# A change to a kernel

A Trainium2 kernel in Tile. Each change is traced through the code before it is run; then its result is given, and at the end why.

## The inputs

From the reference program:

~~~python
D_MODEL = 1024
BATCH = 1
SEQ = 512
DEPTH = 1
HEAD_DIM = 64
Q_BLOCK = 128
A_HEADS = 4
A_PATTERNS = ((128, 1), (512, 4), (2048, 16))
A_GROUPS = 3
A_WIDTH = A_HEADS * HEAD_DIM
B_HEADS = 4
B_WIDTH = B_HEADS * HEAD_DIM
IDX_HEADS = 4
IDX_DIM = 64
TOPK_MAX = 256
C_HEADS = 4
C_WIDTH = C_HEADS * HEAD_DIM
C_LORA_W = 32
C_LORA_A = 32
C_LORA_G = 64
C_LORA_V = 16
C_IN = 3 * C_WIDTH + C_LORA_W + C_LORA_A + C_LORA_G
C_GN_EPS = 64e-5
D_HEADS = 4
D_INNER = D_HEADS * HEAD_DIM
D_GROUPS = 2
D_STATE = 64
D_CONV = 4
D_CHUNK = 128
D_XBC = D_INNER + 2 * D_GROUPS * D_STATE
D_NORM_EPS = 1e-5
N_BRANCH = 4
BRANCH_WIDTH = 256
N_EXPERT_GROUPS = 4
EXPERTS_PER_GROUP = 8
N_EXPERTS = N_EXPERT_GROUPS * EXPERTS_PER_GROUP
TOP_K_EXPERTS = 2
D_EXPERT = 512
MOE_BLOCK = 128
LN_EPS = 1e-5
DEEPNORM_ALPHA = (2 * DEPTH) ** 0.25
DEEPNORM_BETA = (8 * DEPTH) ** -0.25
IN_WIDTH = sum(size for _, size in IN_SEGMENTS)
_first_inputs = first_inputs
_narrow_inputs = first_inputs
def setup_inputs(seed=0):
    out = dict(first_inputs(seed))
    for name, value in second_inputs(seed + 1).items():
        if name != "x":
            out[name + "_2"] = value
    return out
def setup_inputs(seed=0):
    import zlib
    import numpy as np
    out = dict(_drawn_inputs(seed))
    spreads = {}
    factors = {'ctx_2': 8.0,
     'c_ctx_2': 5.579,
     'b_ada_2': 8.0,
     'g_attn_2': 8.0,
     'w_in_2': 3.884,
     'g_qa_2': 8.0,
     'w_uq_2': 8.0,
     'g_kva_2': 8.0,
     'w_ukv_2': 6.491,
     'g_mla_q_2': 8.0,
     'g_mla_k_2': 8.0,
     'g_na_q_2': 8.0,
     'g_na_k_2': 8.0,
     'rpb_2': 8.0,
     'w_mla_o_2': 6.539,
     'w_na_o_2': 4.628,
     'w_out_2': 3.965,
     'g_mlp_2': 6.758}
    for name, (base, spread) in spreads.items():
        noise = np.random.default_rng([zlib.crc32(name.encode()), seed]).standard_normal(out[name].shape)
        drawn = base * np.exp(spread * noise) if base else spread * noise
        out[name] = jnp.asarray(drawn.astype(out[name].dtype))
    for name, factor in factors.items():
        out[name] = (out[name] * factor).astype(out[name].dtype)
    return out
~~~

## The kernel

This version passes the check below. Parts that the changes do not touch are left out, as marked.

~~~python
import math
from contextlib import ExitStack
import numpy as np
import concourse.bass as bass
import concourse.tile as tile
from concourse import mybir
F32 = mybir.dt.float32
F32R = mybir.dt.float32r
I32 = mybir.dt.int32
U32 = mybir.dt.uint32
AF = mybir.ActivationFunctionType
OP = mybir.AluOpType
AX = mybir.AxisListType
D = 1024
T = 512
# ... lines 16 to 19 left out
def ap_of(t, offset, dims):
    return bass.AP(tensor=t.tensor, offset=t.offset + offset, ap=[list(d) for d in dims])
def make_consts():
# ... lines 23 to 47 left out
    t = np.arange(T)
    c["reset"] = np.broadcast_to((t % 64 != 0).astype(np.float32), (P, T)).copy()
# ... lines 50 to 76 left out
def pack_pv(I):
    col = lambda v: np.asarray(v).reshape(-1, 128).T
# ... lines 79 to 87 left out
def pack_pv2(I):
    out = []
    for l in range(2):
        col = lambda n: np.asarray(I[n])[l].reshape(-1, 128).T
# ... lines 92 to 96 left out
def pack_rope_gains(I):
    out = []
    for l in range(2):
        row = []
        for n in ("g_mla_q_2", "g_mla_k_2"):
            g = np.asarray(I[n])[l][64:96]
            row += [g, g[_SWAP]]
        out.append(np.concatenate(row))
# ... lines 105 to 121 left out
def rope_tables():
    f = (np.float32(10000.0) ** (-np.arange(8, dtype=np.float32) / np.float32(8))).astype(np.float32)
    p = np.arange(T).reshape(4, 128)
    ar = (p % 8).astype(np.float32)[:, :, None] * f
    ac = (p // 8).astype(np.float32)[:, :, None] * f
    C = np.concatenate([np.cos(ar), np.cos(ar), np.cos(ac), np.cos(ac)], 2)
# ... lines 128 to 133 stand in the diff
        nc = self.nc
        self.uid = 0
# ... lines 136 to 144 left out
        self.pp = es.enter_context(self.tc.tile_pool(name=self.nm("ps"), bufs=1, space=bass.MemoryType.PSUM))
    def nm(self, s):
        self.uid += 1
        return f"{s}_{self.uid}"
    def ps(self, tag="mm", shape=(128, 512)):
        b = self.ps_bufs[tag]
        return self.pp.tile(list(shape), F32, name=self.nm("p" + tag), tag=tag, bufs=b)
    def mm(self, out, lhsT, rhs, start, stop):
        self.nc.tensor.matmul(out, lhsT, rhs, start=start, stop=stop)
    def load_w(self, src2d, n0, n, kc=None, k0=0):
        if kc is None:
            kc = src2d.shape[0] // 128
        raw = self.wp.tile([128, kc, n], F32, name=self.nm("wr"), tag="wr", bufs=self.wr_bufs)
        self.nc.sync.dma_start(raw, src2d[k0:k0 + kc * 128, n0:n0 + n].rearrange("(c p) n -> p c n", p=128))
        return raw
    def split_w(self, raw, eng="sv"):
        kc, n = raw.shape[1], raw.shape[2]
        hi = self.wp.tile([128, kc, n], F32R, name=self.nm("wh"), tag="wh", bufs=self.wh_bufs)
        lo = self.wp.tile([128, kc, n], F32R, name=self.nm("wl"), tag="wl", bufs=self.wh_bufs)
# ... lines 164 to 169 left out
    def weights(self, src2d, n0, n, kc=None, k0=0):
        return self.split_w(self.load_w(src2d, n0, n, kc, k0))
# ... lines 172 to 178 left out
    def form_b(self, out, w, c0, m, x, kcs, tok):
        n = len(kcs)
        for i, k in enumerate(kcs):
            self.mm3(out, (w[0][:, i, c0:c0 + m], w[1][:, i, c0:c0 + m]),
                     (x[0][:, k, tok], x[1][:, k, tok]), i == 0, i == n - 1)
    def form_a(self, out, x, kcs, tok, w, c0, m):
        n = len(kcs)
        for i, k in enumerate(kcs):
# ... lines 187 to 191 left out
    def t512(self, dt=F32, shape=(128, 512)):
        return self.tpool.tile(list(shape), dt, name=self.nm("t"), tag="t512", bufs=self.t_bufs)
    def t1024(self, shape=(128, 1024), dt=F32):
        return self.tpool.tile(list(shape), dt, name=self.nm("t"), tag="t1024", bufs=self.t2_bufs)
    def small(self, shape, dt=F32, bufs=6):
        w = int(np.prod(shape[1:]))
        tag = "s8" if w <= 8 else "s32" if w <= 32 else "s128"
        return self.tpool.tile(list(shape), dt, name=self.nm("s"), tag=tag, bufs={"s8": 24, "s32": 12, "s128": 6}[tag])
    def block1_load(self, bp):
        nc, A = self.nc, self.A
# ... lines 202 to 204 left out
        w = sum(n for _, n in _PV)
# ... lines 206 to 211 left out
    def block1_xt(self, bp):
        nc, A = self.nc, self.A
        xh = bp.tile([128, 8, T], F32R, name="xth")
        xl = bp.tile([128, 8, T], F32R, name="xtl")
        xn = [self.t1024() for _ in range(4)]
# ... lines 217 to 224 left out
        self.win = A["w_in"][0]
    def proj_b(self, w, c0, m=128):
        p = self.ps()
        self.form_b(p[:m], w, c0, m, self.x, range(8), slice(0, T))
        return p
    def branch_c(self, ob):
        nc, pv, b = self.nc, self.pv, self.b
        V, S = nc.vector, nc.scalar
        lw = self.bp.tile([128, 256], F32, name="lora_w")
        nc.sync.dma_start(lw[0:32], self.A["c_w2"][0])
        nc.sync.dma_start(lw[32:64], self.A["c_a2"][0])
        nc.sync.dma_start(lw[64:128], self.A["c_g2"][0])
        def mixed(w, c0, j):
            p = self.proj_b(w, c0)
            raw = self.t512()
            S.copy(raw, p)
            d = self.t512()
            V.tensor_sub(d[:, 1:], raw[:, :T - 1], raw[:, 1:])
            V.tensor_scalar(d[:, 0:1], raw[:, 0:1], -1.0, None, op0=OP.mult)
            o = self.t512()
            V.scalar_tensor_tensor(o, d, pv["mu"][:, j:j + 1], raw, op0=OP.mult, op1=OP.add)
            return o
# ... lines 247 to 252 stand in the diff
        S.activation(act[64:128], lor[64:128], AF.Sigmoid)
        rkv = [[None] * 3 for _ in range(2)]
        for s in range(3):
# ... lines 256 to 263 stand in the diff
        cs = slice(128 * p, 128 * p + 128)
        col = lambda n: pv[n][:, p:p + 1]
        t512 = self.t512
        ch = lambda t: t.rearrange("p (c l) -> p c l", l=64)
        pu = self.ps("at")
        self.mm(pu, lw[0:32, cs], act[0:32], True, True)
        sg = t512()
        S.activation(sg, pu, AF.Sigmoid, bias=col("w0"))
        pa = self.ps("at")
        self.mm(pa, lw[32:64, cs], act[32:64], True, True)
        a = t512()
        S.activation(a, pa, AF.Sigmoid, bias=col("a0"))
        cum = t512()
        V.tensor_tensor_scan(cum, b["reset"], sg, 0.0, op0=OP.mult, op1=OP.add)
        W = t512()
        S.activation(W, cum, AF.Exp, scale=-EM05)
        Wi = t512()
        S.activation(Wi, cum, AF.Exp, scale=EM05)
        V.tensor_sub(sg, cum, sg)
        Wp = t512()
        S.activation(Wp, sg, AF.Exp, scale=-EM05)
        wr = t512()
# ... lines 286 to 291 stand in the diff
        S.activation(sq, kkr, AF.Square)
        pn = self.ps("at")
# ... lines 294 to 302 left out
        V.scalar_tensor_tensor(km, km, 1.0, k, op0=OP.add, op1=OP.mult)
# ... lines 304 to 308 left out
        Bh, Kh, BW, KW = t512(), t512(), t512(), t512()
        V.tensor_mul(Bh, bb, Wi)
# ... lines 311 to 316 stand in the diff
        self.mm(pb, b["blk1"], rkk, True, True)
        bonus = t512()
        V.tensor_mul(bonus, pb, v)
        units = [(h, c) for c in range(8) for h in range(2)]
        hs = lambda h: slice(64 * h, 64 * h + 64)
# ... lines 322 to 343 left out
        def prod(lhsT, rhs):
            p_ = p864()
# ... lines 346 to 352 stand in the diff
        GT, RB = GB[:, :, 0:64], GB[:, :, 64:128]
        T1, TT = t864(), t864()
        V.tensor_tensor(T1, pg, u8(b["lev1n"]), op=OP.mult)
        V.tensor_tensor(T1, T1, u8(b["id64"]), op=OP.add)
# ... lines 357 to 365 stand in the diff
                T2 = t864()
                V.tensor_add(T2, T1, E)
                T1 = T2
# ... lines 369 to 374 stand in the diff
            p_ = self.ps("at").rearrange("p (c x) -> p c x", x=128)
            for c in range(4 * half, 4 * half + 4):
                for h in range(2):
# ... lines 378 to 383 stand in the diff
        V.tensor_tensor(PT, u8(b["id64"]), ch(W)[:, :, 63:64].to_broadcast([128, 8, 64]), op=OP.mult)
        V.tensor_tensor(PT, PT, prod(M1, BWn), op=OP.add)
# ... lines 386 to 388 left out
            self.mm(ph[hs(h), c], KWn[hs(h), c], Vn[hs(h), c], False, True)
        H = t864()
# ... lines 391 to 396 stand in the diff
            sn = self.small([128, 64])
            V.tensor_add(sn, pc, H[:, c])
            St.append(sn)
        py = p864()
        for h, c in units:
            if c:
# ... lines 403 to 408 stand in the diff
        self.mm(pm, b["blk1"], Y, True, True)
        V.scalar_tensor_tensor(Y, pm, -1.0 / 64, Y, op0=OP.mult, op1=OP.add)
# ... lines 411 to 415 left out
        S.activation(rs, pvr, AF.Sqrt, scale=1.0 / 64, bias=self.eps[64e-5])
# ... lines 417 to 421 left out
        self.mm(pg2, lw[64:128, cs], act[64:128], True, True)
        V.tensor_tensor(Y, Y, pg2, op=OP.mult)
        ob(p, Y)
    def branch_d(self, ob):
        nc, pv, b = self.nc, self.pv, self.b
        V, S = nc.vector, nc.scalar
        t512 = self.t512
        sel = b["sel"].rearrange("p (a x) -> p a x", x=128)
        selh = b["selh"].rearrange("p (a x) -> p a x", x=128)
        w = self.weights(self.win, 5060, 4)
        pd = self.ps()
        self.form_b(pd[0:4], w, 0, 4, self.x, range(8), slice(0, T))
        dt = t512()
        u, e, q = t512(), t512(), t512()
        R = slice(0, 4)
        V.tensor_scalar(u[R], pd[R], pv["dtb"][R], None, op0=OP.add)
        V.tensor_scalar(e[R], u[R], -1.0, None, op0=OP.mult)
        V.tensor_tensor(e[R], u[R], e[R], op=OP.min)
        S.activation(e[R], e[R], AF.Exp)
        V.tensor_scalar(q[R], e[R], 1.0, None, op0=OP.add)
        S.activation(dt[R], q[R], AF.Ln)
        V.tensor_scalar(q[R], q[R], 1.0, None, op0=OP.subtract)
        z = t512()
        V.tensor_scalar(z[R], q[R], 0.0, None, op0=OP.is_equal)
# ... lines 446 to 450 left out
        V.scalar_tensor_tensor(dt[R], u[R], 0.0, q[R], op0=OP.max, op1=OP.add)
# ... lines 452 to 454 left out
        cs = t512()
        V.tensor_scalar(u[R], dt[R], al[R], None, op0=OP.mult)
# ... lines 457 to 462 stand in the diff
        tok = self.small([128, 4, 3, 4])
        pt = self.ps("tr")
        for c in range(4):
            for i, src in enumerate((dt, cs, ce)):
# ... lines 467 to 470 left out
        def conv(w, c0, j):
            p = self.proj_b(w, c0)
# ... lines 473 to 476 left out
            for k in (2, 1, 0):
                s = 3 - k
                V.scalar_tensor_tensor(o[:, s:], raw[:, :T - s], pv["cw"][:, 4 * k + j:4 * k + j + 1], o[:, s:],
                                       op0=OP.mult, op1=OP.add)
            r = t512()
            S.activation(r, o, AF.Silu)
            return r
# ... lines 484 to 490 stand in the diff
            p = self.proj_b(w, 128 * g)
            z_ = t512()
# ... lines 493 to 503 left out
        for g in range(2):
            xd, xe = t512(), t512()
            p = nat(xT[g])
            V.tensor_tensor(hv(xd), hv(p), tok[:, :, 0, 2 * g:2 * g + 2][:, :, :, None].to_broadcast([128, 4, 2, 64]), op=OP.mult)
# ... lines 508 to 513 stand in the diff
            G = slice(64 * g, 64 * g + 64)
            for c in range(4):
                k = slice(128 * c, 128 * c + 128)
# ... lines 517 to 521 left out
        for h in range(4):
            p = self.ps("at")
            self.mm(p, selh[R, h], cs[R], True, True)
            d = t512()
            v3 = lambda t: t.rearrange("p (c l) -> p c l", c=4)
            V.tensor_tensor(v3(d), v3(p), tok[:, :, 1, h:h + 1].to_broadcast([128, 4, 128]), op=OP.subtract)
            V.tensor_scalar(d, d, 0.0, None, op0=OP.min)
            V.tensor_tensor(v3(d), v3(d), b["triu"][:, None, :].to_broadcast([128, 4, 128]), op=OP.add)
# ... lines 530 to 535 stand in the diff
            self.mm(p, sel[R, a], cs[R], True, True)
            e_ = t512()
            S.activation(e_, p, AF.Exp)
# ... lines 539 to 543 left out
        for c in range(3):
            k = slice(128 * c, 128 * c + 128)
            p = self.ps("tr", (128, 128))
            for g in range(2):
                G = slice(64 * g, 64 * g + 64)
# ... lines 549 to 552 left out
            else:
                for a in range(2):
                    V.scalar_tensor_tensor(n[:, 64 * a:64 * a + 64], st[-1][:, 64 * a:64 * a + 64],
                                           Ed[a][:, 128 * c + 127:128 * c + 128], p[:, 64 * a:64 * a + 64],
# ... lines 557 to 562 stand in the diff
                k = slice(128 * c, 128 * c + 128)
                for a in range(2):
                    o_ = slice(64 * a, 64 * a + 64)
# ... lines 566 to 580 left out
            ob(g, y)
# ... lines 582 to 589 left out
    def attend(self, P, heads, nk, vals, out, q):
        kt = nk // 128
        per = 4 // kt
        for i0 in range(0, len(heads), per):
            hh = heads[i0:i0 + per]
            pt = self.ps("tr")
            for i, h in enumerate(hh):
# ... lines 597 to 602 left out
            for i, h in enumerate(hh):
# ... lines 604 to 607 left out
    def branch_a(self, ob):
        nc, b = self.nc, self.b
        V, S = nc.vector, nc.scalar
        sel = b["sel"].rearrange("p (a x) -> p a x", x=128)
        O, NM, L = [], [], []
        R = slice(0, 4)
        for g in range(3):
            qk = []
            for s in range(2):
                w = self.weights(self.win, 768 * s + 256 * g, 256)
                ts = []
                for p in range(2):
                    ps = self.proj_b(w, 128 * p)
                    t = self.t512()
                    if g == 0:
                        S.copy(t, ps)
                    else:
# ... lines 625 to 630 stand in the diff
            Vn = self.values_a(w, tiles)
# ... lines 632 to 637 stand in the diff
                sb = self.t1024((128, 4, 256))[:, :, :nk]
                q = slice(128 * n, 128 * n + 128)
                for par in range(2):
                    hs = slice(64 * par, 64 * par + 64)
# ... lines 642 to 665 left out
        V.tensor_tensor(lo[R], NM[0][R], NM[1][R], op=OP.min)
        V.tensor_tensor(lo[R], lo[R], NM[2][R], op=OP.min)
# ... lines 668 to 677 left out
        for p in range(2):
# ... lines 679 to 684 left out
            ob(p, O[0][p])
    def branch_b(self, ob):
        nc, b = self.nc, self.b
        V, S = nc.vector, nc.scalar
        iq = []
        w = self.weights(self.win, 3072, 256)
        for p in range(2):
# ... lines 692 to 697 stand in the diff
        nc.sync.dma_start(raw[:, :, 64:132], src)
        w = self.split_w(raw)
        ik = self.t512()
        S.copy(ik, self.proj_b(w, 0))
        iw = self.small([128, 4, 4])
        pw = self.ps("tr").rearrange("p (a x) -> p a x", a=4)
        for n in range(4):
            self.form_a(pw[:, n, 0:4], self.x, range(8), slice(128 * n, 128 * n + 128), w, 128, 4)
        V.tensor_copy(iw, pw[:, :, 0:4])
        qk = []
        for s in range(2):
            w = self.weights(self.win, 2304 + 256 * s, 256)
            ts = []
            for p in range(2):
                t = self.t512()
# ... lines 713 to 723 stand in the diff
            bias = self.t512()
            if n == 0:
                V.tensor_copy(bias[:, 0:128], b["tril"])
            else:
                sc = self.t512()
                for h in range(4):
                    hs = slice(64 * (h % 2), 64 * (h % 2) + 64)
# ... lines 731 to 738 left out
                V.tensor_add(sc[:, diag], sc[:, diag], b["tril"])
                m8 = self.small([128, 8])
# ... lines 741 to 746 stand in the diff
            for h in range(4):
                hs = slice(64 * (h % 2), 64 * (h % 2) + 64)
# ... lines 749 to 763 left out
        for p in range(2):
            ob(p, out[p])
    def row_bcast(self, pool, src, n, name):
# ... lines 767 to 791 stand in the diff
        for i in range(2):
            V.bn_stats(st[:, i], x[:, 512 * i:512 * i + 512])
# ... lines 794 to 799 left out
        V.tensor_scalar(out, x, rs, nm, op0=OP.mult, op1=OP.add)
        V.tensor_mul(out, out, g)
        V.tensor_add(out, out, b)
    def out_ln1(self, mh, ml, x1d, x1):
        nc, A = self.nc, self.A
        V = nc.vector
        xs = [self.t1024() for _ in range(4)]
        for t in range(4):
            nc.sync.dma_start(xs[t], A["x"][0, t * 128:(t + 1) * 128, :])
        for jj in range(4):
            w = self.weights(A["w_out"][0], 256 * jj, 256)
            for t in range(0, 4, 2):
                p = self.ps().rearrange("p (a x) -> p a x", a=2)
                for i in range(2):
                    self.form_a(p[:, i], (mh, ml), range(8), slice(128 * (t + i), 128 * (t + i) + 128), w, 0, 256)
                    cs = slice(256 * jj, 256 * jj + 256)
                    V.scalar_tensor_tensor(xs[t + i][:, cs], xs[t + i][:, cs], ALPHA, p[:, i], op0=OP.mult, op1=OP.add)
        g = self.t1024()
        nc.sync.dma_start(g, ap_of(A["ln1_g"], 0, [[0, 128], [1, D]]))
        b = self.t1024()
        nc.sync.dma_start(b, ap_of(A["ln1_b"], 0, [[0, 128], [1, D]]))
# ... lines 821 to 823 left out
    def routing(self, rp, x1, rt):
        nc, A = self.nc, self.A
        V, S = nc.vector, nc.scalar
        tl = lambda shape, name, dt=F32: rp.tile(list(shape), dt, name=name)
# ... lines 828 to 832 left out
        nc.sync.dma_start(br[:, 0:4], ap_of(A["r_group_b"], 0, [[0, 128], [1, 4]]))
        nc.sync.dma_start(br[:, 4:36], ap_of(A["r_expert_b"], 0, [[0, 128], [1, 32]]))
# ... lines 835 to 881 left out
        V.tensor_tensor(r4, r4, den.to_broadcast([128, 4, 2]), op=OP.mult)
        ek = tl([128, 4, 2], "ek")
        V.scalar_tensor_tensor(ek, gi[:, :, 0:1].to_broadcast([128, 4, 2]), 8.0, ei[:, :, 0:2], op0=OP.mult, op1=OP.add)
        oh = tl([128, 2, 4, 32], "oh")
        for k in range(2):
            V.tensor_tensor(oh[:, k], iota[:, None, 0:32].to_broadcast([128, 4, 32]),
                            ek[:, :, k:k + 1].to_broadcast([128, 4, 32]), op=OP.is_equal)
        oa = tl([128, 4, 32], "oa")
        V.tensor_add(oa, oh[:, 0], oh[:, 1])
# ... lines 891 to 900 left out
        for k in range(2):
            V.tensor_tensor(w[:, k], pf[:, :, 0:32], oh[:, k], op=OP.mult)
# ... lines 903 to 906 left out
        V.tensor_scalar(nov, cnt, 64.0, None, op0=OP.is_gt)
        V.tensor_scalar(dv, pos, 64.0, None, op0=OP.is_ge)
# ... lines 909 to 914 left out
        for k in range(2):
            V.tensor_tensor(w[:, k], ovs[:, None, :].to_broadcast([128, 4, 32]), oh[:, k], op=OP.mult)
# ... lines 917 to 919 left out
        V.tensor_scalar(isov, dv, 1.0, None, op0=OP.min)
        V.scalar_tensor_tensor(so, so, 31.0, dv, op0=OP.add, op1=OP.add)
        V.tensor_sub(so, so, ek)
        V.tensor_tensor(so, so, isov, op=OP.mult)
# ... lines 924 to 931 left out
        V.tensor_scalar(ge, dd, 0.0, None, op0=OP.is_ge)
        V.scalar_tensor_tensor(oc, dd, 1.0, ge, op0=OP.is_le, op1=OP.mult)
        V.tensor_tensor(dd, dd, oc, op=OP.mult)
        par, s128 = tl([128, 4, 2], "par"), tl([128, 4, 2], "s128")
        V.tensor_reduce(par, dd, axis=AX.X, op=OP.add)
        V.scalar_tensor_tensor(s128, par, 64.0, pm, op0=OP.mult, op1=OP.add)
# ... lines 938 to 976 left out
        V.tensor_tensor(b1, bc(ovs), bi, op=OP.is_le)
        V.tensor_tensor(b2, bc(ov), bi, op=OP.is_gt)
# ... lines 979 to 985 left out
    def experts(self, mp, idx, io, ie, x1d, yd):
        nc, A, tc = self.nc, self.A, self.tc
        V, S = nc.vector, nc.scalar
# ... lines 989 to 995 left out
        def ffn(xg, es_, rows, to):
# ... lines 997 to 1004 left out
            for name in ("e_gate", "e_up"):
                p = self.ps()
                for h in range(2):
                    w = [wtile(name, e, h) for e in es_]
                    for k in range(4):
                        for i in range(n):
                            o = slice(64 * i, 64 * i + 64)
                            self.mm(p[o], xt[:, 4 * h + k, o], w[i][:, k], h == 0 and k == 0, h == 1 and k == 3)
                pgu.append(p)
            s = mp.tile([128, 512], F32, name=self.nm("sg"), tag="s2", bufs=4)
# ... lines 1015 to 1021 left out
            py = [self.ps("at") for _ in range(2)]
            for h in range(2):
                w = [wtile("e_down", e, h) for e in es_]
                for f in range(2):
                    for half in range(2):
                        for i in range(n):
                            o = slice(64 * i, 64 * i + 64)
                            self.mm(py[half][o], ht[:, 2 * h + f, o], w[i][:, f, 512 * half:512 * half + 512],
                                    h == 0 and f == 0, h == 1 and f == 1)
            y = mp.tile([128, D], F32, name=self.nm("y"), tag="x4", bufs=6)
            for half in range(2):
                V.tensor_copy(y[:rows, 512 * half:512 * half + 512], py[half][:rows])
            nc.gpsimd.indirect_dma_start(out=yd, out_offset=bass.IndirectOffsetOnAxis(ap=to, axis=0),
                                         in_=y[:rows], in_offset=None, bounds_check=2 * T - 1, oob_is_err=False)
        for i in range(16):
            xg = mp.tile([128, D], F32, name=self.nm("xg"), tag="x4", bufs=6)
# ... lines 1038 to 1040 left out
            yield
        tab, eid = tc.dram_tile([64, 2, 16], I32, name="ovtab"), tc.dram_tile([1, 16], I32, name="oveid")
# ... lines 1043 to 1045 left out
        with tc.For_i(0, nb, 1) as b:
# ... lines 1047 to 1051 left out
            xg = mp.tile([64, D], F32, name=self.nm("xg"), tag="x4", bufs=6)
# ... lines 1053 to 1055 left out
    def combine(self, mp, rt, x1d, yd, x2):
        nc, A = self.nc, self.A
        V = nc.vector
        tl = lambda w, dt=F32: mp.tile([128, w], dt, name=self.nm("cb"), tag="x4" if w == D else f"cb{w}", bufs=6 if w == D else 4)
        g, b = tl(D), tl(D)
        nc.sync.dma_start(g, ap_of(A["ln2_g"], 0, [[0, 128], [1, D]]))
        nc.sync.dma_start(b, ap_of(A["ln2_b"], 0, [[0, 128], [1, D]]))
        for m in range(4):
# ... lines 1064 to 1069 left out
            for k in range(2):
                y = tl(D)
# ... lines 1072 to 1074 left out
    def block2_load(self, gp):
        nc, A = self.nc, self.A
        w = sum(n for _, n in _PV2)
# ... lines 1078 to 1087 left out
        self.gtd = self.tc.dram_tile([2, 2, 2, D], F32, name="gtd")
# ... lines 1089 to 1091 left out
    def ada(self, l):
        nc, A = self.nc, self.A
        V, S = nc.vector, nc.scalar
        wa = A["w_ada_2"][l]
        cv = self.cvec.rearrange("p (k v) -> p k v", v=2)
        for part in (1, 0, 2, 4, 3, 5):
            p = self.ps()
            for h in range(4):
                w = self.load_w(wa, D * part, D, kc=2, k0=256 * h)
                for i in range(2):
# ... lines 1102 to 1114 stand in the diff
                    self.tp(pt[:, 2 * k:2 * k + 2], row[0:2, 128 * k:128 * k + 128])
                j = 2 * (part // 3) + (1 - part % 3)
                dst = self.modc[:, l, :, j].rearrange("p v k -> p k v")
                src = pt[:, 0:16].rearrange("p (k v) -> p k v", v=2)
                if part % 3 == 1:
                    g = self.pv2[l]["ga" if part < 3 else "gm"]
                    V.scalar_tensor_tensor(dst, src, 1.0, g[:, :, None].to_broadcast([128, 8, 2]), op0=OP.add, op1=OP.mult)
                else:
                    V.tensor_copy(dst, src)
            yield
# ... lines 1125 to 1129 left out
    def norm_mod(self, xs, a, sh):
        V, S = self.nc.vector, self.nc.scalar
        nt = len(xs)
        xn = []
        for x in xs:
            y, ss = self.t1024(), self.small([128, 1])
            S.activation(y, x, AF.Square, accum_out=ss)
            r = self.rstd([128, 1], ss, D)
# ... lines 1138 to 1153 left out
    def fb(self, w, c0, x, nt, kcs=range(8), m=128):
        p = self.ps()
        n = len(kcs)
        for i, k in enumerate(kcs):
# ... lines 1158 to 1160 left out
    def fa(self, out, x, t, w, c0, m, kcs=range(8)):
        n = len(kcs)
        s = slice(128 * t, 128 * t + 128)
        for i, k in enumerate(kcs):
            X = (x[0][k // 2][:, k % 2, s], x[1][k // 2][:, k % 2, s])
            self.mm3(out, X, (w[0][:, i, c0:c0 + m], w[1][:, i, c0:c0 + m]), i == 0, i == n - 1)
    def lora(self, l, col, nch, gain, h, nt):
        V, S = self.nc.vector, self.nc.scalar
        N = 128 * nt
        hi, lo, sq = [], [], []
        for jj in range(nch // 2):
            w = self.weights(self.w2in[l], col + 256 * jj, 256)
            hi.append(self.t1024((128, 2, N), F32R))
            lo.append(self.t1024((128, 2, N), F32R))
            for i in range(2):
                p = self.fb(w, 128 * i, h, nt)
                g = gain[:, 2 * jj + i:2 * jj + i + 1]
# ... lines 1178 to 1197 left out
    def mla_qkv(self, l, h, nt, ctx, want_q):
        nc, A, V, S = self.nc, self.A, self.nc.vector, self.nc.scalar
        pv = self.pv2[l]
        rg = self.small([128, 4, 32])
        nc.sync.dma_start(rg, ap_of(A["ropeg"][l], 0, [[0, 128], [1, 128]]))
        hv = lambda t: t[:, 0:768].rearrange("p (h x) -> p h x", h=8)
        sw = lambda ap: ap.rearrange("p h (a s x) -> p h a s x", a=2, s=2)
        def rope_tab(t, k):
            if ctx:
                return None
            cg, sg = self.small([128, 1, 32]), self.small([128, 1, 32])
            V.tensor_tensor(cg[:, 0], self.rope[:, t, 0], rg[:, 2 * k], op=OP.mult)
            V.tensor_tensor(sg[:, 0], self.rope[:, t, 1], rg[:, 2 * k + 1], op=OP.mult)
            return cg, sg
        def rope(dst, src, tab, k, n):
# ... lines 1213 to 1215 left out
            cg, sg = tab
            a, b = self.t512()[:, 0:32 * n].rearrange("p (h x) -> p h x", h=n), self.t512()[:, 0:32 * n].rearrange("p (h x) -> p h x", h=n)
            V.tensor_tensor(a, src, cg.to_broadcast([128, n, 32]), op=OP.mult)
            for i in range(2):
                V.tensor_tensor(sw(b)[:, :, :, i], sw(src)[:, :, :, 1 - i],
                                sw(sg)[:, :, :, i].to_broadcast([128, n, 2, 8]), op=OP.mult)
            V.tensor_add(dst, a, b)
        Q = None
        if want_q:
            cq, rq = self.lora(l, 2048, 6, pv["gqa"], h, nt)
            mq = [self.t1024() for _ in range(nt)]
            for jj in range(3):
                w = self.weights(A["w_uq_2"][l], 256 * jj, 256)
                for t in range(nt):
                    p = self.ps()
                    self.fa(p[:, 0:256], cq, t, w, 0, 256, range(6))
                    S.activation(mq[t][:, 256 * jj:256 * jj + 256], p[:, 0:256], AF.Copy, scale=rq[:, t:t + 1])
            Q = [self.t1024((96, 2, 128 * nt)) for _ in range(4)]
# ... lines 1234 to 1244 left out
        wr = self.weights(self.w2in[l], 3072, 32)
# ... lines 1246 to 1252 left out
        w = self.split_w(self.load_w(A["w_ukv_2"][l], 0, D))
        K = [self.t1024((96, 1024 // (128 * nt), 128 * nt)) for _ in range(8 * 128 * nt // 1024)]
        Vt = [self.t512() for _ in range(nt)]
        per = 1024 // (128 * nt)
# ... lines 1257 to 1279 left out
    def na_qkv(self, l, h, nt, want_q):
        A, V, S = self.A, self.nc.vector, self.nc.scalar
        pv = self.pv2[l]
        N = 128 * nt
        out = []
        for s, g in ((0, "nq"), (1, "nk")):
# ... lines 1286 to 1288 left out
            tiles = [self.t1024((128, 2, N)) for _ in range(2)]
            for jj in range(2):
                w = self.weights(self.w2in[l], 3104 + 512 * s + 256 * jj, 256)
                for t in range(nt):
# ... lines 1293 to 1301 left out
                    self.heads_t(lambda i: xn[:, 128 * i:128 * i + 128], pv[g],
                                 lambda i: tiles[jj][:, :, 128 * t:128 * t + 128], 0, 2, 2)
            out.append(tiles)
        Vt = [self.t512() for _ in range(nt)]
        for jj in range(2):
            w = self.weights(self.w2in[l], 3104 + 1024 + 256 * jj, 256)
            for t in range(nt):
                p = self.ps()[:, 0:256]
                self.fa(p, h, t, w, 0, 256)
                S.copy(Vt[t][:, 256 * jj:256 * jj + 256], p)
# ... lines 1312 to 1331 left out
        V, S = self.nc.vector, self.nc.scalar
        l = self.small([128, 1])
        V.tensor_scalar(m, m, -scale, None, op0=OP.mult)
        S.activation(P, src, AF.Exp, scale=scale, bias=m, accum_out=l)
        V.reciprocal(l, l)
        V.tensor_scalar(P, P, l, None, op0=OP.mult)
    def mla_attention(self, Q, keys, vals, nt):
        V, S = self.nc.vector, self.nc.scalar
        nk = sum(n for _, n in keys)
        y = [self.t1024((128, 2, 128 * nt)) for _ in range(2)]
        for pr in range(4):
            for t in range(nt):
                Ps = []
                for h in (2 * pr, 2 * pr + 1):
                    p = self.ps("s", (128, 1024))
                    o = 0
                    for tiles, n in keys:
                        per = 1024 // n
                        k0 = 0
                        while k0 < n:
# ... lines 1352 to 1364 left out
    def na_attention(self, l, Q, K, Vt, Vs, Kc, Vc):
        nc, A, V, S = self.nc, self.A, self.nc.vector, self.nc.scalar
        y = [self.t1024((128, 2, T)) for _ in range(2)]
        for pr in range(4):
# ... lines 1369 to 1373 left out
            for t in range(4):
                Ps = []
                w0 = _WSTART[t]
                for i in range(2):
                    hs = slice(64 * i, 64 * i + 64)
# ... lines 1379 to 1393 left out
    def na_dense(self, Q, K, Vt, nt):
        V, S = self.nc.vector, self.nc.scalar
        nk = 128 * nt
        y = [self.t1024((128, 2, nk)) for _ in range(2)]
        for pr in range(4):
            for t in range(nt):
                Ps = []
                for i in range(2):
                    hs = slice(64 * i, 64 * i + 64)
# ... lines 1403 to 1419 left out
    def gate_rows(self, l, which, v):
        g = self.t1024()
        self.nc.sync.dma_start(g, ap_of(self.gtd[l, which, v], 0, [[0, 128], [1, D]]))
        return g
    def merge2(self, l, h, ys, xs, v):
        A, V, S = self.A, self.nc.vector, self.nc.scalar
        nt = len(xs)
        N = 128 * nt
# ... lines 1428 to 1430 left out
        for jj in range(4):
            mh.append(self.t1024((128, 2, N), F32R))
            ml.append(self.t1024((128, 2, N), F32R))
            acc = [None, None]
            for b in range(2):
                wg = self.weights(self.w2in[l], D * b + 256 * jj, 256)
                wy = self.weights(wo[b], 256 * jj, 256)
                for i in range(2):
                    sg = self.t512()[:, 0:N]
                    S.activation(sg, self.fb(wg, 128 * i, h, nt), AF.Sigmoid)
                    p = self.fb(wy, 128 * i, Y[b], nt, range(4))
                    V.tensor_tensor(sg, sg, p, op=OP.mult)
                    if b == 0:
                        acc[i] = sg
                    else:
                        V.tensor_add(sg, sg, acc[i])
                        self.split(mh[-1][:, i], ml[-1][:, i], sg)
        gt = self.gate_rows(l, 0, v)
        for jj in range(4):
            w = self.weights(A["w_out_2"][l], 256 * jj, 256)
            cs = slice(256 * jj, 256 * jj + 256)
            for t in range(nt):
# ... lines 1453 to 1455 left out
                V.tensor_tensor(u, p, gt[:, cs], op=OP.mult)
                V.tensor_add(xs[t][:, cs], xs[t][:, cs], u)
    def mlp(self, l, h, xs, v):
        A, V, S = self.A, self.nc.vector, self.nc.scalar
        nt = len(xs)
        N = 128 * nt
        acc = [self.t1024() for _ in range(nt)]
        for kb in range(4):
            hh, hl = [], []
            for jj in range(4):
                w = self.weights(A["w_ff1_2"][l], D * kb + 256 * jj, 256)
# ... lines 1467 to 1474 left out
            for jj in range(4):
                w = self.weights(A["w_ff2_2"][l], 256 * jj, 256, kc=8, k0=D * kb)
                cs = slice(256 * jj, 256 * jj + 256)
                for t in range(nt):
                    p = self.ps()[:, 0:256]
                    self.fa(p, (hh, hl), t, w, 0, 256)
                    if kb == 0:
                        S.copy(acc[t][:, cs], p)
                    else:
                        V.tensor_tensor(acc[t][:, cs], acc[t][:, cs], p, op=OP.add)
        gt = self.gate_rows(l, 1, v)
        for t in range(nt):
            V.tensor_mul(acc[t], acc[t], gt)
            V.tensor_add(xs[t], xs[t], acc[t])
    def context(self, kvd):
        nc, A = self.nc, self.A
        xs = [self.t1024() for _ in range(2)]
# ... lines 1492 to 1541 left out
    def kv_dram(self):
        out = []
        for l in range(2):
            d = {}
            for k, p, w in (("K", 96, 1024), ("V", 128, 512), ("NK", 128, 512), ("NV", 128, 512)):
                d[k] = [self.tc.dram_tile([p, w], F32, name=f"kv{k}{l}{i}") for i in range(2)]
            out.append(d)
        return out
def build(tc, A, out):
    nc = tc.nc
    with ExitStack() as es:
        k = Kernel(tc, A, es)
        gp = es.enter_context(tc.tile_pool(name="gp", bufs=1))
        k.block2_load(gp)
        k.w2in = A["w_in_2"]
        x1d = tc.dram_tile([T, D], F32, name="x1d")
# ... lines 1558 to 1567 stand in the diff
            with tc.tile_pool(name="xp1", bufs=1) as xp:
                k.block1_load(k.bp)
# ... lines 1570 to 1582 stand in the diff
                for j in range(8):
                    k.split(mh[:, j], ml[:, j], acc[j])
                x1 = [k.t1024() for _ in range(4)]
                k.out_ln1(mh, ml, x1d, x1)
        with ExitStack() as ph:
# ... lines 1588 to 1592 left out
            x1 = [rp.tile([128, D], F32, name=f"x1_{t}") for t in range(4)]
# ... lines 1594 to 1596 left out
            for _ in k.experts(mp, idx, io, ie, x1d, yd):
                pass
            x2 = [mp.tile([128, D], F32, name=f"x2_{t}") for t in range(4)]
# ... lines 1600 to 1602 left out
        with ExitStack() as ph:
            k.psum(ph, mm=2, tr=2, s=2)
            rp = ph.enter_context(tc.tile_pool(name="rope", bufs=1))
            k.rope = rp.tile([128, 4, 2, 32], F32, name="rope")
            nc.sync.dma_start(k.rope, A["rope"])
# ... lines 1608 to 1616 stand in the diff
                nc.sync.dma_start(xs[t], x2d[128 * t:128 * t + 128, :])
            for l in range(2):
# ... lines 1619 to 1622 left out
_DIRECT = ["x", "w_in", "c_w2", "c_a2", "c_g2", "w_branch", "w_out", "ln1_g", "ln1_b", "r_group", "r_group_b", "r_expert",
           "r_expert_b", "e_gate", "e_up", "e_down", "ln2_g", "ln2_b", "ctx_2", "w_ada_2", "b_ada_2", "w_in_2", "w_uq_2",
# ... lines 1625 to 1627 left out
def kernel(**inputs):
    import concourse.bacc as _bacc
    from concourse.bass_utils import run_bass_kernel_spmd as _run
# ... lines 1631 to 1639 left out
    out = nc.dram_tensor("out_0_dram", (1, T, D), F32, kind="ExternalOutput").ap()
# ... lines 1641 to 1644 left out
~~~

## The check

Each version is built for the chip and then run in the instruction-level simulator with its race detector on. The run must end, and the outputs must be finite and agree with the reference within bounds. A version can fail by a data race, a semaphore race, a deadlock, NaN or inf, wrong values, a read of memory that it has not written, or a refusal by the build. The simulator fills memory that was never written with NaN and refuses most reads of bytes that still belong to an earlier tile. Tile gives a tile its slot at its first write; tiles of one tag take their slots in the order in which the code first writes them, while other ready work may be reordered; a deadlock over slots is found when the kernel is built. The race detector takes semaphore waits and drains, with what follows from them, as order. Queue order serves between TensorE's matmuls and transposes, except in the row-tile case below; on another engine it does not order a compute instruction's write after an earlier compute instruction's read, whatever the distance. It also counts as data races, when nothing orders them, two engines on one PSUM bank and 32-partition quadrant, reads included; two matmuls from different row tiles of one tiling mode into one bank and quadrant; and two Pool instructions in which different Q7 cores both read or both write the same 16 partitions, the cores being counted from each operand's start partition. A wait on an engine's compute instruction covers its earlier compute instructions. Most reads of SBUF or PSUM bytes last written under another tensor's name are refused, padding included.

## Change 1, to the kernel above

~~~diff
--- before.py
+++ after.py
@@ -128,6 +128,27 @@
     S = np.concatenate([-np.sin(ar), np.sin(ar), -np.sin(ac), np.sin(ac)], 2)
     return np.ascontiguousarray(np.stack([C, S], 2).transpose(1, 0, 2, 3).astype(np.float32))
 ROPE = rope_tables()
+def run(g):
+    try:
+        while True:
+            next(g)
+    except StopIteration as e:
+        return e.value
+def weave(main, fill, k):
+    owed = 0.0
+    while True:
+        try:
+            next(main)
+        except StopIteration as e:
+            return e.value
+        owed += k
+        while owed >= 1:
+            owed -= 1
+            next(fill, None)
+        yield
+def chain(*gens):
+    for g in gens:
+        yield from g
 class Kernel:
     def __init__(self, tc, A, es):
         self.tc, self.nc, self.A, self.es = tc, tc.nc, A, es
@@ -247,6 +268,7 @@
         base = 3396
         w = self.weights(self.win, base + 768, 128)
         lor = mixed(w, 0, 6)
+        yield
         act = self.t512()
         S.activation(act[0:32], lor[0:32], AF.Tanh)
         V.tensor_copy(act[32:64], lor[32:64])
@@ -256,8 +278,8 @@
             w = self.weights(self.win, base + 256 * s, 256)
             for p in range(2):
                 rkv[p][s] = mixed(w, 128 * p, 2 * s + p)
-        for p in range(2):
-            self.branch_c_pair(p, *rkv[p], act, lw, ob)
+            yield
+        yield from weave(self.branch_c_pair(0, *rkv[0], act, lw, ob), self.branch_c_pair(1, *rkv[1], act, lw, ob), 1)
     def branch_c_pair(self, p, r, k, v, act, lw, ob):
         nc, pv, b = self.nc, self.pv, self.b
         V, S = nc.vector, nc.scalar
@@ -286,6 +308,7 @@
         V.tensor_sub(ch(wr), ch(cum)[:, :, 63:64].to_broadcast([128, 8, 64]), ch(cum))
         Wr = t512()
         S.activation(Wr, wr, AF.Exp, scale=-EM05)
+        yield
         kkr = t512()
         V.tensor_scalar(kkr, k, col("kk"), None, op0=OP.mult)
         sq = t512()
@@ -311,6 +334,7 @@
         V.tensor_mul(Kh, km, Wi)
         V.tensor_mul(BW, bb, Wr)
         V.tensor_mul(KW, km, Wr)
+        yield
         rkk = t512()
         V.scalar_tensor_tensor(rkk, r, col("rk"), km, op0=OP.mult, op1=OP.mult)
         pb = self.ps("at")
@@ -346,7 +370,9 @@
             for h, c in units:
                 self.mm(p_[hs(h), c], lhsT[hs(h), c], rhs[hs(h), c], True, True)
             return p_
+        yield
         GB, AK = ab(Bh), ab(Kh)
+        yield
         pg = prod(AR[:, 0], ch(Bh))
         u8 = lambda ap: ap[:, None, :].to_broadcast([128, 8, 64])
         lev = b["lev"].rearrange("p (a x) -> p a x", x=64)
@@ -357,9 +383,11 @@
         V.tensor_tensor(TT, GT, u8(lev[:, 0]), op=OP.mult)
         V.tensor_tensor(TT, TT, u8(b["id64"]), op=OP.add)
         for l in range(1, 6):
+            yield
             NT, P1 = t864(), t864()
             V.tensor_tensor(NT, GT, u8(lev[:, l]), op=OP.mult)
             S.copy(P1, prod(NT, T1))
+            yield
             ET = prod(P1, TT)
             if l < 5:
                 E = prod(TT, P1)
@@ -369,6 +397,7 @@
             TT2 = t864()
             V.tensor_add(TT2, TT, ET)
             TT = TT2
+        yield
         S.copy(X[:, :, 1, :], prod(AK[:, :, 0:64], Vn))
         M = self.t1024((128, 8, 128))
         for half in range(2):
@@ -378,6 +407,7 @@
                     self.mm(p_[hs(h), c - 4 * half], TT[hs(h), c], X[hs(h), c].rearrange("p a x -> p (a x)"), True, True)
             S.copy(M[:, 4 * half:4 * half + 4], p_)
         M1, M2 = M[:, :, 0:64], M[:, :, 64:128]
+        yield
         Q = t864()
         V.tensor_tensor(Q, prod(M1, RB), AR[:, 1], op=OP.add)
         PT = t864()
@@ -391,6 +421,7 @@
         S.copy(H, ph)
         St = [None, H[:, 0]]
         for c in range(1, 7):
+            yield
             pc = self.ps("tr", (128, 64))
             for h in range(2):
                 self.mm(pc[hs(h)], PT[hs(h), c], St[c][hs(h)], True, True)
@@ -403,6 +434,7 @@
                 self.mm(py[hs(h), c], St[c][hs(h)], Q[hs(h), c], True, False)
             self.mm(py[hs(h), c], M2[hs(h), c], RB[hs(h), c], c == 0, False)
             self.mm(py[hs(h), c], Vn[hs(h), c], AK[hs(h), c, 64:128], False, True)
+        yield
         Y = t512()
         S.copy(ch(Y), py)
         pm = self.ps("at")
@@ -457,6 +489,7 @@
         for c in range(4):
             k = slice(128 * c, 128 * c + 128)
             V.tensor_tensor_scan(cs[R, k], self.c["ones"][R], u[R, k], 0.0, op0=OP.mult, op1=OP.add)
+        yield
         ce = t512()
         c4 = lambda t: t[R].rearrange("p (c l) -> p c l", l=128)
         V.tensor_sub(c4(ce), c4(cs)[:, :, 127:128].to_broadcast([4, 4, 128]), c4(cs))
@@ -484,7 +517,9 @@
         w1 = self.weights(self.win, 4548, 256)
         w2 = self.weights(self.win, 4804, 256)
         xT = [conv(w1, 0, 0), conv(w1, 128, 1)]
+        yield
         bT, cT = conv(w2, 0, 2), conv(w2, 128, 3)
+        yield
         w = self.weights(self.win, 4292, 256)
         zs = []
         for g in range(2):
@@ -508,6 +543,7 @@
             V.tensor_tensor(hv(xe), hv(xd), dte[:, :, 2 * g:2 * g + 2][:, :, :, None].to_broadcast([128, 4, 2, 64]), op=OP.mult)
             Xd.append(xd)
             Xe.append(xe)
+        yield
         SC = []
         for g in range(2):
             p = self.ps("at")
@@ -530,6 +566,7 @@
             S.activation(d, d, AF.Exp)
             V.tensor_mul(d, d, SC[h // 2])
             MT.append(d)
+            yield
         Ct, Ed = [], []
         for a in range(2):
             p = self.ps("at")
@@ -557,6 +594,7 @@
                                            op0=OP.mult, op1=OP.add)
             st.append(n)
         for g in range(2):
+            yield
             G = slice(64 * g, 64 * g + 64)
             p, po = self.ps("at"), self.ps("at")
             for c in range(4):
@@ -625,6 +663,7 @@
                         S.copy(t.rearrange("p (r i) -> p i r", r=4), ps.rearrange("p (i r) -> p i r", r=4))
                     ts.append(t)
                 qk.append(ts)
+                yield
             qT, kT = qk
             w = self.weights(self.win, 1536 + 256 * g, 256)
             tiles = [slice(128 * i, 128 * i + 128) if g == 0 else slice(i, T, 4) for i in range(4)]
@@ -632,6 +671,7 @@
             og = [self.t512() for _ in range(2)]
             nm, l = self.t512(), self.t512()
             for n in range(4):
+                yield
                 k0 = max(0, n - 1) if g == 0 else n
                 nk = 128 * (n + 1 - k0)
                 mask = (b["tril"] if nk == 128 else b["band"]) if g == 0 else b["tril"] if g == 1 else b["res4"]
@@ -692,6 +732,7 @@
             t = self.t512()
             S.copy(t, self.proj_b(w, 128 * p))
             iq.append(t)
+        yield
         raw = self.wp.tile([128, 8, 132], F32, name=self.nm("wr"), tag="wr", bufs=self.wr_bufs)
         src = self.win[:, 3328:3396].rearrange("(c p) n -> p c n", p=128)
         nc.sync.dma_start(raw[:, :, 0:64], src[:, :, 0:64])
@@ -713,11 +754,13 @@
                 S.copy(t, self.proj_b(w, 128 * p))
                 ts.append(t)
             qk.append(ts)
+            yield
         qT, kT = qk
         w = self.weights(self.win, 2816, 256)
         Vn = self.values_a(w, [slice(128 * i, 128 * i + 128) for i in range(4)])
         out = [self.t512() for _ in range(2)]
         for n in range(4):
+            yield
             q = slice(128 * n, 128 * n + 128)
             nk = 128 * (n + 1)
             diag = slice(nk - 128, nk)
@@ -741,6 +784,8 @@
                 for i in range(16):
                     V.max(m8, sc[:, :nk])
                     V.match_replace(sc[:, :nk], m8, sc[:, :nk], MARK)
+                    if i % 4 == 3:
+                        yield
                 V.tensor_scalar(bias[:, :nk], sc[:, :nk], MARK, NEG, op0=OP.not_equal, op1=OP.mult)
             P = []
             ls, mx = self.small([128, 4]), self.small([128, 4])
@@ -767,25 +812,31 @@
         t = pool.tile([128, n], F32, name=name)
         self.nc.sync.dma_start(t, ap_of(src, 0, [[0, 128], [1, n]]))
         return t
-    def merge(self, o, n, acc, first):
+    def gates(self, n, gd):
+        for jj in range(4):
+            wg = self.weights(self.win, 5064 + D * n + 256 * jj, 256)
+            for h in range(2):
+                sg = self.t512()
+                self.nc.scalar.activation(sg, self.proj_b(wg, 128 * h), AF.Sigmoid)
+                self.nc.scalar.dma_start(gd[2 * jj + h], sg)
+                yield
+    def merge(self, o, n, gd, acc, first):
         nc = self.nc
-        V, S = nc.vector, nc.scalar
+        V = nc.vector
         oh, ol = self.t1024((128, 2, T), F32R), self.t1024((128, 2, T), F32R)
         self.split(oh, ol, o)
         wb = self.split_w(self.load_w(self.A["w_branch"][0, n], 0, D))
-        for jj in range(4):
-            wg = self.weights(self.win, 5064 + D * n + 256 * jj, 256)
-            for h in range(2):
-                j = 2 * jj + h
-                sg = self.t512()
-                S.activation(sg, self.proj_b(wg, 128 * h), AF.Sigmoid)
-                p = self.ps()
-                self.form_b(p, wb, 128 * j, 128, (oh, ol), range(2), slice(0, T))
-                if first:
-                    V.tensor_tensor(acc[j], sg, p, op=OP.mult)
-                else:
-                    V.tensor_tensor(sg, sg, p, op=OP.mult)
-                    V.tensor_add(acc[j], acc[j], sg)
+        for j in range(8):
+            sg = self.t512()
+            nc.sync.dma_start(sg, gd[j])
+            p = self.ps()
+            self.form_b(p, wb, 128 * j, 128, (oh, ol), range(2), slice(0, T))
+            if first:
+                V.tensor_tensor(acc[j], sg, p, op=OP.mult)
+            else:
+                V.tensor_tensor(sg, sg, p, op=OP.mult)
+                V.tensor_add(acc[j], acc[j], sg)
+        yield
     def layer_norm(self, x, g, b, out):
         V, S = self.nc.vector, self.nc.scalar
         st = self.small([128, 2, 6])
@@ -1102,13 +1153,15 @@
                     for q in range(4):
                         self.mm(p[32 * q:32 * q + 2, 0:256], cv[:, 2 * h + i], w[:, i, 256 * q:256 * q + 256],
                                 h == 0 and i == 0, h == 3 and i == 1)
-            row, ba = self.t1024(), self.t1024()
-            nc.sync.dma_start(ba[0:2], ap_of(A["b_ada_2"][l], D * part, [[0, 2], [1, D]]))
+                if h < 3:
+                    yield
+            row = self.t1024()
+            nc.sync.dma_start(row[0:2], ap_of(A["b_ada_2"][l], D * part, [[0, 2], [1, D]]))
             for q in range(4):
                 cs = slice(256 * q, 256 * q + 256)
-                V.tensor_tensor(row[0:2, cs], p[32 * q:32 * q + 2, 0:256], ba[0:2, cs], op=OP.add)
+                V.tensor_tensor(row[0:2, cs], row[0:2, cs], p[32 * q:32 * q + 2, 0:256], op=OP.add)
             if part in (2, 5):
-                nc.sync.dma_start(self.gtd[l, part // 3], row[0:2])
+                nc.gpsimd.dma_start(self.gtd[l, part // 3], row[0:2])
             else:
                 pt = self.ps("tr")
                 for k in range(8):
@@ -1558,10 +1611,11 @@
         x2d = tc.dram_tile([T, D], F32, name="x2d")
         yd = tc.dram_tile([2 * T, D], F32, name="yd")
         rt = tc.dram_tile([T, 2], F32, name="rt")
+        gd = [[tc.dram_tile([128, T], F32, name=f"gd{n}_{j}") for j in range(8)] for n in range(4)]
         kvd = k.kv_dram()
         with ExitStack() as ph:
             k.psum(ph, mm=3, tr=2, at=3)
-            k.wr_bufs, k.wh_bufs, k.t_bufs, k.t2_bufs = 3, 2, 24, 10
+            k.wr_bufs, k.wh_bufs, k.t_bufs, k.t2_bufs = 3, 2, 29, 12
             k.wp = ph.enter_context(tc.tile_pool(name="wp1", bufs=1))
             k.tpool = ph.enter_context(tc.tile_pool(name="tp1", bufs=1))
             k.bp = ph.enter_context(tc.tile_pool(name="bp1", bufs=1))
@@ -1570,13 +1624,14 @@
                 k.block1_xt(xp)
                 o = [k.t1024((128, 2, T)) for _ in range(4)]
                 ob = lambda n: lambda p, y: nc.vector.tensor_copy(o[n][:, p], y)
-                k.branch_c(ob(2))
-                k.branch_d(ob(3))
-                k.branch_b(ob(1))
-                k.branch_a(ob(0))
+                fill = chain(k.gates(2, gd[2]), k.gates(3, gd[3]), k.gates(1, gd[1]), k.gates(0, gd[0]), k.ada(0), k.ada(1))
                 acc = [k.t512() for _ in range(8)]
-                for i, n in enumerate((2, 3, 1, 0)):
-                    k.merge(o[n], n, acc, i == 0)
+                run(weave(k.branch_c(ob(2)), fill, 1.3))
+                run(weave(chain(k.branch_d(ob(3)), k.merge(o[2], 2, gd[2], acc, True), k.branch_b(ob(1)),
+                                k.merge(o[3], 3, gd[3], acc, False), k.branch_a(ob(0))), fill, 0.6))
+                run(fill)
+                run(k.merge(o[1], 1, gd[1], acc, False))
+                run(k.merge(o[0], 0, gd[0], acc, False))
             with tc.tile_pool(name="mp1", bufs=1) as mp:
                 mh = mp.tile([128, 8, T], F32R, name="mh")
                 ml = mp.tile([128, 8, T], F32R, name="ml")
@@ -1608,9 +1663,6 @@
             k.wr_bufs, k.wh_bufs, k.t_bufs, k.t2_bufs = 3, 2, 13, 28
             k.wp = ph.enter_context(tc.tile_pool(name="wp2", bufs=1))
             k.tpool = ph.enter_context(tc.tile_pool(name="tp2", bufs=1))
-            for l in range(2):
-                for _ in k.ada(l):
-                    pass
             k.context(kvd)
             xs = [k.t1024() for _ in range(4)]
             for t in range(4):
~~~

### Trace

1. Hunks in order.
- Helpers `run`, `weave`, `chain`: Python generator control only.
- `branch_c`: yields after `lor` and after each of three `rkv` loads. The two sequential `branch_c_pair` calls become `weave(pair 0, pair 1, 1)`.
- `branch_c_pair`: yields added; tags t512, t1024, PSUM "at" and "tr".
- `branch_d`, `branch_a`, `branch_b`: yields only.
- `gates`: sigmoids into `sg` (t512), stored to DRAM `gd` on the scalar queue.
- `merge`: loads `gd[j]`, no gate projection, one yield.
- `ada`: yields at h < 3 while `p` (PSUM "mm") is open; bias loaded into `row`, added in place; `gtd` stored from gpsimd.
- `build`: 32 `gd` DRAM tiles, t_bufs 24 to 29, t2_bufs 10 to 12, fill chain, `acc` requested earlier, ada moved out of block 2.

2. `weave` alone. One trip is `next(main)`; on `StopIteration`, `return e.value`; otherwise `owed += k`, then `next(fill, None)` for each whole unit, then `yield`. There is no drain of `fill` when `main` ends. So the number of `fill` steps equals the floor of k times the yields of `main`. Whether that leaves work undone depends on each caller.

3. The outer callers. `fill` is one chain object passed to two weaves, then `run(fill)` loops `next(g)` until `StopIteration`. Nothing of gates or ada is lost there. The two main chains run to their own `StopIteration`, so their last segments run. Closed by `run(fill)`.

4. The inner caller: `yield from weave(self.branch_c_pair(0, ...), self.branch_c_pair(1, ...), 1)`. Does pair 1 finish? Yields in one pair: after `Wr` (1), after `KW` (2), before `GB, AK` (3), after it (4), two per level for l = 1 to 5 (14), before `S.copy(X...` (15), before `Q` (16), six for c = 1 to 6 (22), before `Y = t512()` (23). None depends on p in the printed lines, so both have 23.
- Trip 1: pair 0 runs to yield 1, owed = 1, pair 1 runs to its yield 1.
- Trip 12: both stand at yield 12.
- Trip 23: pair 0 runs to yield 23 (its `py` matmuls issued), and pair 1 runs to yield 23.
- Trip 24: `next(main)` runs pair 0 from `Y = t512()` through `ob(p, Y)` and raises `StopIteration`; weave returns at once, before its `next(fill, None)`.
Pair 1 got 23 steps where 24 are needed. Its generator object has no other reference and is not in `fill`.

5. What the lost segment contained. After the last yield come `S.copy(ch(Y), py)`, the mean and variance matmuls, the `lw`/`act` gating, and `ob(p, Y)`. For p = 1 none is emitted. `ob` is `nc.vector.tensor_copy(o[n][:, p], y)`, so `o[2][:, 1]` is the 512 floats per partition that this call alone would write. Any hidden extra yield would be in both pairs alike and would leave pair 1 one segment short all the same, so the left-out lines do not alter the count.

6. Who reads that half? `k.merge(o[2], 2, gd[2], acc, True)` does `self.split(oh, ol, o)` with `oh`, `ol` shaped (128, 2, T) and `form_b` over `range(2)`. The body of `split` is left out, but the target and source are the full tile, and chunk 1 of `oh`/`ol` is used as a moving operand for every j. So bytes 2048 to 4095 of `o[2]` are read without any write under that tile's name.

7. What those bytes hold. `o[2]` is a t1024 tile whose slot is given at its first write, `ob(0, Y)`. Before that the same tag served four `xn` tiles, and per pair at least M, with further (partly left-out) products. With 12 slots the slot is probably a reused one, which is a read of an earlier tile's data; an unused one would give memory never written, filled with NaN. Either way the first thing wrong is the read.

8. Are the gates written before they are read? `branch_c` yields 1 + 3 + 23 = 27 times; 27 × 1.3 = 35.1, so 35 fill steps. Gates need 4 × 8 = 32. Thus all `gd` tiles are stored in code order before any merge loads them. Tile tracks the dependence. Closed by the count.

9. `ada` changes. `row[0:2]` is fully loaded for 1024 columns, then each quarter is added with `p[32 * q:32 * q + 2, 0:256]`: one SBUF and one PSUM input, which VectorE accepts by the Trainium skill's page "PSUM — Partial Sum Buffer". The DMA touches SBUF and DRAM only. `cvec`, `modc` and `pv2` come from `block2_load`, before phase 1. `p` holds one of three mm banks over yields; main consumes its `proj_b` results within a segment, so two remain. Closes on the printed lines.

10. PSUM in the woven pairs. `py` is held over yield 23 by both pairs. `p864`'s tag is left out; with "at" = 3, pair 0 copies its `py` and frees a bank before `pm` needs one. Pair 1's `py` is simply never read; no instruction waits on that read. Other products (`pg`, `ET`, `E`, `ph`) are consumed within the segment. No cycle appears.

11. t512 pressure. Around yield 2: `act` and `rkv` make 7, pair 1 holds about five (`a`, `W`, `Wi`, `Wp`, `Wr`), and pair 0 peaks near eight: about 20. When pair 1 then peaks, pair 0 keeps roughly six, near 21 of 29. Several tiles stand in left-out lines, so an exact count cannot be formed. `acc` takes no slot until merge's first write, so calling `t512()` early costs nothing here. A slot deadlock remains possible, not shown.

12. Space. Growth is 5 × 2 KiB + 2 × 4 KiB = 18 KiB per partition. Known: t512 58, t1024 48, weights 24 + 32, `xth` and `xtl` 32, which is 194 KiB, before smalls, constants and gp. The skill's "SBUF — State Buffer" page puts usable space near 208 KiB. The constants' shapes are mostly left out, so the total cannot be formed; a refusal is a lesser possibility.

13. Ranking. The lost final segment of pair 1 is certain on every schedule: `weave` returns on the `StopIteration` of pair 0 with pair 1 parked at its 23rd yield. Merge 2 then reads the half of `o[2]` that nothing wrote. Slot deadlock or a space refusal would come earlier, at build, but neither follows from the printed lines. The forecast is a read of unwritten or stale tile memory at `self.split(oh, ol, o)`.

Verdict before the run: it reads memory that it has not written, or goes out of bounds (chance of passing: 3 in 100).

### Result

The version was refused by the build.

~~~text
ValueError: Not enough space for pool "xp1" with 32 kb per partition, max_allocated=0 in MemoryType.SB. There was 26.59375 kb per partition left
  Pool allocated at kernel.py:1622
  line 1694, in kernel: build(tc, args, out)
  line 1605, in build: with ExitStack() as es:
~~~

## Trying a fix

Pool "xp1" needs 32 KiB and 26.59375 is left, so 5.40625 is missing; step 12 left the total open. The line setting `t_bufs` to 29 and `t2_bufs` to 12 added 18 KiB. A repair must free that without starving slots. `acc` now holds eight t512 tiles through `branch_b` and `branch_a`, whose old bound was 24, so 32 is safe there. Raw weights are split at once, so two `wr` slots of 8 KiB suffice; `t2_bufs` 11 adds one slot for the `row` of `ada`. One fault lies behind it. Step 5 shows pair 1's lost tail, which needs draining. In program order the woven pairs also keep up to twelve `sn` tiles alive until `py`, against six `s128` slots; writing each sum into its own `H[:, c]` needs none.

~~~diff
--- before.py
+++ after.py
@@ -280,5 +280,7 @@
                 rkv[p][s] = mixed(w, 128 * p, 2 * s + p)
             yield
-        yield from weave(self.branch_c_pair(0, *rkv[0], act, lw, ob), self.branch_c_pair(1, *rkv[1], act, lw, ob), 1)
+        second = self.branch_c_pair(1, *rkv[1], act, lw, ob)
+        yield from weave(self.branch_c_pair(0, *rkv[0], act, lw, ob), second, 1)
+        yield from second
     def branch_c_pair(self, p, r, k, v, act, lw, ob):
         nc, pv, b = self.nc, self.pv, self.b
@@ -426,7 +428,6 @@
             for h in range(2):
                 self.mm(pc[hs(h)], PT[hs(h), c], St[c][hs(h)], True, True)
-            sn = self.small([128, 64])
-            V.tensor_add(sn, pc, H[:, c])
-            St.append(sn)
+            V.tensor_add(H[:, c], pc, H[:, c])
+            St.append(H[:, c])
         py = p864()
         for h, c in units:
@@ -1616,5 +1617,5 @@
         with ExitStack() as ph:
             k.psum(ph, mm=3, tr=2, at=3)
-            k.wr_bufs, k.wh_bufs, k.t_bufs, k.t2_bufs = 3, 2, 29, 12
+            k.wr_bufs, k.wh_bufs, k.t_bufs, k.t2_bufs = 2, 2, 32, 11
             k.wp = ph.enter_context(tc.tile_pool(name="wp1", bufs=1))
             k.tpool = ph.enter_context(tc.tile_pool(name="tp1", bufs=1))
~~~

The new counts free 8 KiB of `wr` and 4 KiB of t1024 and spend 6 KiB on t512, leaving 32.59375 KiB for the 32 needed. Pair 1 now runs its last segment, and the states need no `s128` slot. The main risk is the left-out part of `branch_c_pair`: more t1024 tiles per pair than the likely five could still deadlock over slots. A PSUM tile held over a yield there could do so too. Chance of passing: 66 in 100.

The patched version passed the check.

The run confirms that the patched version builds and meets the bounds in the simulator; it was not run on a chip. The new counts take 6 KiB less in all, which cures the refusal. Given up are the third `wr` slot and one of the two added t1024 slots; setting `t2_bufs` to 10 alone would also free enough space, untested. The drain restores pair 1's tail. In `ada` the raw `w` is not split, as the text before the diff says of raw weights; its matmuls read it directly, and they come before the next yield. In program order eleven `sn` tiles, not twelve, are open when pair 0 issues `py`. With six slots the seventh, pair 0's fourth, would wait for a slot that only a matmul of a later `py` frees, and pair 0's `py` matmul for `c` = 2 needs none of that tile's successors. So a deadlock over `s128` does not follow from the printed lines.

## Why change 1 failed

The rule is that all pools open together must fit in a partition, which the build's message states. The 32 KiB of "xp1" is `xth` and `xtl`, each 8 × 512 × 4 bytes = 16 KiB, untouched by the change. With the old counts 44.59375 KiB would have been left, 12.59375 more than needed; that slack protected these lines. The new `gd` tiles come from `tc.dram_tile` and take no SBUF.

On a chip. The build refuses this version, so no program exists and nothing reaches a chip.

The trace in hindsight. Step 12 went wrong. It had the growth and 194 KiB of large pools, then closed with "a refusal is a lesser possibility". Uses in the printed code give a floor. `reset`, `selh`, `sel`, `lev`, `band` and the smaller masks imply about 10.5 KiB. `lora_w` adds 1 KiB, and the small tiles at their printed widths about 3 KiB. That makes about 208.5 KiB, above the 224 − 16 = 208 KiB of the Trainium skill's page "SBUF — State Buffer", before `pv`, `modc` and the identity are counted. Some of those widths are read from uses only.

Step 13 therefore ranked the refusal below a fault that needs a built program. It also said that a slot deadlock does not follow from the printed lines, and for tag `s128` none does: each pair writes six `sn` tiles and the weave interleaves two pairs over six slots, but each tile stays in use only until its own `py` matmul. The trace never counted that tag.

Steps 4 to 6 hold by count. The failing version was never run, because the refusal came first, so neither the missing `ob` nor the read inferred in step 7 was seen; the patched version drains pair 1.

To carry over. When a change raises the slot counts of a large tag, multiply by the slot bytes and form at least a lower bound of all pools open together, taking constants' widths from how they are indexed. A build refusal over space comes before any fault of the running program.
